# A change to a kernel

A Trainium2 kernel in Tile for eight cores. Each change is traced through the code before it is run; then its result is given, and at the end why.

## The inputs

From the reference program:

~~~python
D_MODEL = 1024
BATCH = 1
SEQ = 512
DEPTH = 2
CTX_LEN = 256
GRID_W = 64
N_EVEN = (DEPTH + 1) // 2
N_ODD = DEPTH // 2
EPS = 1e-6
RET_HEADS = 4
RET_HEAD_DIM = D_MODEL // 8
RET_W = RET_HEADS * RET_HEAD_DIM
RET_CHUNK = 128
ROPE_BASE = 10000.0
ROPE_PAIRS = (RET_HEAD_DIM // 8, 3 * RET_HEAD_DIM // 16, 3 * RET_HEAD_DIM // 16)
CONV_CH = D_MODEL // 2
CONV_K = 31
EVEN_IN = 4 * RET_W + 2 * CONV_CH
EVEN_MIX = RET_W + CONV_CH
POOL_CH = D_MODEL // 2
POOL_WINDOWS = (2, 4, 8, 16)
POOL_GROUPS = len(POOL_WINDOWS)
POOL_GC = POOL_CH // POOL_GROUPS
SG_CH = D_MODEL // 2
SG_GROUPS = 4
SG_GC = SG_CH // SG_GROUPS
SG_CHUNK = 128
ODD_IN = POOL_CH + 2 * SG_CH
ODD_MIX = POOL_CH + SG_CH
D_FF = ((8 * D_MODEL // 3 + 255) // 256) * 256
kernel_name = 'hybrid_retention_conformer_pool_gmlp_prefix_dit'
_first_inputs = setup_float32
_narrow_inputs = setup_float32
~~~

The reference program's inputs, by name, type and shape, before any split over the cores:

~~~text
x: bfloat16 [1, 512, 1024]
c: bfloat16 [1, 1024]
ctx: bfloat16 [1, 256, 1024]
c_ctx: bfloat16 [1024]
ada_w: bfloat16 [2, 1024, 6144]
ada_b: bfloat16 [2, 6144]
norm_w: bfloat16 [2, 2, 1024]
even_w_in: bfloat16 [1, 1024, 3072]
even_w_out: bfloat16 [1, 1024, 1024]
ret_decay_logit: bfloat16 [1, 2, 4]
conv_dw_w: bfloat16 [1, 31, 512]
conv_ln_w: bfloat16 [1, 512]
conv_ln_b: bfloat16 [1, 512]
odd_w_in: bfloat16 [1, 1024, 1536]
odd_w_out: bfloat16 [1, 1024, 1024]
pool_w: bfloat16 [1, 4, 128, 128]
pool_scale: bfloat16 [1, 512]
sg_ln_w: bfloat16 [1, 512]
sg_ln_b: bfloat16 [1, 512]
sg_w: bfloat16 [1, 4, 128, 128]
sg_b: bfloat16 [1, 4, 128]
ffn_w_gate: bfloat16 [2, 1024, 2816]
ffn_w_up: bfloat16 [2, 1024, 2816]
ffn_w_down: bfloat16 [2, 2816, 1024]
final_norm_w: bfloat16 [1024]
~~~

## The kernel

This version passes the check below. Parts that the changes do not touch are left out, as marked.

~~~python
import numpy as np
import ml_dtypes
import concourse.bass as bass
from concourse import mybir
BF = mybir.dt.bfloat16
F32 = mybir.dt.float32
AF = mybir.ActivationFunctionType
OP = mybir.AluOpType
G = [list(range(8))]
ALL = ("core_a", "core_b", "hbm")
EPS = 1e-6
POOL_WINDOWS = (2, 4, 8, 16)
def input_shard_spec():
    return {
        "ffn_w_gate": (None, None, ALL),
        "ffn_w_up": (None, None, ALL),
        "ffn_w_down": (None, ALL, None),
    }
def _rope_tables():
    l, lc = 512, 256
    pairs = (16, 24, 24)
    t = np.arange(l)
    xs = (np.full(l, float(lc)), (t // 64).astype(np.float64), (t % 64).astype(np.float64))
    cs = (np.arange(lc).astype(np.float64), np.zeros(lc), np.zeros(lc))
    def ang(ps):
        out = []
        for p, n in zip(ps, pairs):
            freq = 10000.0 ** (-np.arange(n) / n)
            out.append(p[:, None] * freq[None, :])
        return np.concatenate(out, axis=1)
# ... lines 31 to 35 left out
def _pool_tables():
    L = 512
    A = np.zeros((4, L, L))
# ... lines 39 to 56 left out
def kernel(tc, ins, outs):
    nc = tc.nc
    V, A, GP, PE, SP = nc.vector, nc.scalar, nc.gpsimd, nc.tensor, nc.sync
# ... lines 60 to 74 left out
    ET = mybir.EngineType
# ... lines 76 to 81 left out
    ):
        cur = [P]
        def T(shape, dt, name):
            return cur[0].tile(shape, dt, name=name)
        def TP(shape, dt, name):
            return P.tile(shape, dt, name=name)
        pctr = [0]
        def PS(shape, dt=F32, b=None):
            if b is None:
                b = pctr[0] % 7
                pctr[0] += 1
            return PSP.tile(shape, dt, name="ps", tag=f"ps{b}")
        def bank(b=None):
            return PS([128, 512], b=b)
        def dep(i, on):
            tc.add_manual_dep(i.ins, on.ins.name, mybir.DependencyInfo(mybir.DependencyClass.Sync, mybir.DependencyReason.DATA), reason="dma order")
        bulk = []
        depth = [3]
        gate_on = [None]
        def bload(t, src):
            i = SP.dma_start(out=t, in_=src)
            if len(bulk) >= depth[0]:
                dep(i, bulk[-depth[0]])
            if gate_on[0] is not None:
                dep(i, gate_on[0])
                gate_on[0] = None
            bulk.append(i)
            return i
        def act(out, in_, func, **kw):
            return A.activation(out=out, in_=in_, func=func, **kw)
        def tt(out, a, b, op):
            return V.tensor_tensor(out=out, in0=a, in1=b, op=op)
        def ts(out, a, s1, op0, s2=None, op1=None):
            if op1 is None:
                return V.tensor_scalar(out=out, in0=a, scalar1=s1, scalar2=None, op0=op0)
            return V.tensor_scalar(out=out, in0=a, scalar1=s1, scalar2=s2, op0=op0, op1=op1)
        def stt(out, a, s1, b, op0, op1, **kw):
            return V.scalar_tensor_tensor(out=out, in0=a, scalar=s1, in1=b, op0=op0, op1=op1, **kw)
        LNEXP = "natural_log_exp_and_others"
        epool = tc.sbuf_pool(name="early", bufs=1)
        cur[0] = epool.__enter__()
        big = T([128, 12, 1024], BF, "big")
        hT = T([128, 8, 768], BF, "hT")
        xt = big[:, 0:6, :]
        xn = big[:, 6:12, :]
        cvec = T([16, 128], BF, "cvec")
        vecA = T([34, 128], BF, "vecA")
        vecB = T([26, 128], BF, "vecB")
        idp = TP([128, 2, 128], BF, "idp")
        ident = idp[:, 0, :]
        permt = idp[:, 1, :]
        It = T([128, 896], F32, "It")
        xv = ins["x"][0].rearrange("(i p) d -> p i d", p=128)
        SP.dma_start(out=cvec[0:8, :], in_=ins["c"].rearrange("o (k p) -> (o k) p", p=128))
        SP.dma_start(out=cvec[8:16, :], in_=ins["c_ctx"].rearrange("(k p) -> k p", p=128))
        SP.dma_start(out=idp[:], in_=ident_d[:])
        SP.dma_start(out=xt[:, 0:2, :], in_=xv[:, 0:2, :])
        GP.iota(It[:], pattern=[[1, 896]], base=-384, channel_multiplier=0, allow_small_or_imprecise_dtypes=True)
        A.preload_act_table_set(LNEXP)
        epst = TP([128, 1], F32, "epst")
        onet = TP([128, 1], F32, "onet")
        ones = TP([128, 128], BF, "ones")
        junk = TP([128, 512], BF, "junk")
# ... lines 145 to 148 left out
        wbank = WPS.tile([128, 512], F32, name="wbank")
        def warm(n):
            for _ in range(n):
                PE.matmul(wbank[:], lhsT=ones[:], rhs=junk[:], start=True, stop=True)
        pid = nc.partition_id()
# ... lines 154 to 166 left out
        ada0a = T([128, 8, 256], BF, "ada0a")
        SP.dma_start(out=ada0a[:], in_=adak[0][:, :, bass.ds(pid * 256, 256)])
        SP.dma_start(out=basec[:], in_=base_d[bass.ds(pid, 1)].rearrange("o p f -> (o p) f"))
        bulk.append(SP.dma_start(out=xt[:, 2:4, :], in_=xv[:, 2:4, :]))
        GP.dma_start(out=cw[0:16, 0:64], in_=ins["conv_dw_w"][0][0:16, bass.ds(pid * 64, 64)])
        GP.dma_start(out=cw[0:15, 64:128], in_=ins["conv_dw_w"][0][16:31, bass.ds(pid * 64, 64)])
        GP.dma_start(out=vecB[0:4, :], in_=ins["pool_scale"].rearrange("o (k p) -> (o k) p", p=128))
        GP.dma_start(out=vecB[4:8, :], in_=ins["sg_ln_w"].rearrange("o (k p) -> (o k) p", p=128))
        GP.dma_start(out=vecB[8:12, :], in_=adab[0][bass.ds(pid * 4 + 16, 4), :])
        GP.dma_start(out=vecB[12:18, :], in_=adab[1][bass.ds(pid * 6, 6), :])
        GP.dma_start(out=vecB[18:22, :], in_=ins["conv_ln_w"].rearrange("o (k p) -> (o k) p", p=128))
        GP.dma_start(out=vecB[22:26, :], in_=ins["conv_ln_b"].rearrange("o (k p) -> (o k) p", p=128))
        ewi = ins["even_w_in"][0].rearrange("(k p) n -> p k n", p=128)
        wab = T([128, 8, 128], BF, "wab")
        wk = T([128, 8, 128], BF, "wk")
        wq = T([128, 8, 128], BF, "wq")
        wv = T([128, 8, 128], BF, "wv")
        wgg = T([128, 8, 128], BF, "wgg")
        ktab = T([128, 2, 768], BF, "ktab")
        xo = T([64, 1024], BF, "xo")
        ada0b = T([128, 8, 512], BF, "ada0b")
        ewo = T([128, 8, 1024], BF, "ewo")
        ada1 = T([128, 8, 768], BF, "ada1")
        sgw = T([64, 4, 128], BF, "sgw")
        def loads_1():
            bload(wab[:, :, 0:64], ewi[:, :, bass.ds(pid * 64 + 2048, 64)])
            bload(wab[:, :, 64:128], ewi[:, :, bass.ds(pid * 64 + 2560, 64)])
            bload(wk[:], ewi[:, :, bass.ds(hd * 128 + 512, 128)])
# ... lines 195 to 208 left out
            bload(sgw[:], ins["sg_w"][0].rearrange("g q p -> q g p")[bass.ds(sh * 64, 64), :, :])
        def load_ffn(i, part=None, prev=None):
            al = TP if i == 0 else T
            if part in (None, 0):
                wg_ = al([128, 8, 352], BF, f"fwg{i}")
                wu_ = al([128, 8, 352], BF, f"fwu{i}")
                wd_ = al([128, 3, 1024], BF, f"fwd{i}")
            else:
                wg_, wu_, wd_ = prev
            for hf in range(2):
                for w_, nm in ((wg_, "ffn_w_gate"), (wu_, "ffn_w_up")):
                    if part in (None, hf):
                        bload(w_[:, 4 * hf:4 * hf + 4], ins[nm][i].rearrange("(k p) n -> p k n", p=128)[:, 4 * hf:4 * hf + 4])
            if part in (None, 1):
                bload(wd_[:, 0:2, :], ins["ffn_w_down"][i][0:256, :].rearrange("(k p) n -> p k n", p=128))
                bload(wd_[0:96, 2, :], ins["ffn_w_down"][i][256:352, :])
            return wg_, wu_, wd_
        def sigm(t, w):
            act(t, t, AF.Exp, scale=-1.0)
            act(t, t, AF.Ln, bias=w)
            act(t, t, AF.Exp, scale=-1.0)
# ... lines 230 to 234 left out
        V.tensor_copy(out=cs[:], in_=cps[:])
# ... lines 236 to 239 left out
        V.reciprocal(out=ce[:], in_=ce[:])
# ... lines 241 to 245 left out
        vA = TP([128, 34], F32, "vA")
# ... lines 247 to 250 left out
        def sq_act(i):
            act(sqj[:], xt[:, i, :], AF.Square, accum_out=ssq[:, i:i + 1])
        def sq_dve(i):
            stt(sqv[:], xt[:, i, :], 1.0, xt[:, i, :], OP.mult, OP.mult, accum_out=ssq[:, i:i + 1])
        def rst_of(i):
            act(rst[:, i:i + 2], ssq[:, i:i + 2], AF.Ln, scale=1.0 / 1024, bias=epst[:])
            act(rst[:, i:i + 2], rst[:, i:i + 2], AF.Exp, scale=-0.5)
        def xnorm(i):
            ts(xn[:, i, :], xt[:, i, :], rst[:, i:i + 1], OP.mult)
# ... lines 260 to 269 left out
        V.tensor_copy(out=lgt[:], in_=lgb16[:])
# ... lines 271 to 283 left out
        V.tensor_copy(out=vA[:], in_=vAp[:])
# ... lines 285 to 294 left out
        ffn0 = load_ffn(0, 0)
        with tc.collective(replica_groups=G, shared_outs=[modA[:]], sems=1) as cc:
            inc = cc.remote_dma_broadcast_einops(modA[:], modAs[:], remote_sem=cc.sems[0], repeat="R p j v -> S p R j v")
            cc.wait_inc(cc.sems[0], inc, acquire=[modA[:]])
        tpb = [PS([128, 2, 512], BF, b=3 + j) for j in range(4)]
        def xT(k, i):
            PE.transpose(tpb[k // 2][:, k % 2, 128 * i:128 * i + 128], xn[:, i, 128 * k:128 * k + 128], ident)
# ... lines 302 to 308 left out
        GP.tensor_tensor(out=Dc[:], in0=c1[:], in1=c2[:], op=OP.add)
# ... lines 310 to 314 left out
        V.tensor_copy(out=cwT[:], in_=cwps[:])
        cdg = T([128, 16, 64], BF, "cdg")
        GP.tensor_tensor(out=cdg[:], in0=i2[:].unsqueeze(1).to_broadcast([128, 16, 64]), in1=cwT[:].unsqueeze(2).to_broadcast([128, 16, 64]), op=OP.mult)
# ... lines 318 to 340 left out
        def hqv(k):
            return hq[:, k, :, bass.ds(sh, 1), :].rearrange("p S o i -> p S (o i)")
        def v32(t):
            return t.rearrange("p (S i) -> p S i", i=32)
# ... lines 345 to 366 left out
        V.tensor_copy(out=U2[64:128, 0:511], in_=U2[0:64, 16:527])
# ... lines 368 to 388 left out
        def qtv(a):
            return ktv[:, a, :, bass.ds(sh, 1), :].rearrange("p S o i -> p S (o i)")
# ... lines 391 to 402 left out
        with tc.collective(replica_groups=G, shared_outs=[crecv[:]], sems=1) as cc:
            inc = cc.remote_dma_broadcast_einops(crecv[:], csend[:].rearrange("p (S t) -> p S t", t=64), remote_sem=cc.sems[0], rearrange="R p S t -> S p R t")
            cc.wait_inc(cc.sems[0], inc, acquire=[crecv[:]])
        for k in range(8):
            if k % 2 == 0:
# ... lines 408 to 410 left out
        def dview(j):
            src, s0 = (Ds, 384 - 128 * j) if j < 4 else (Dc, 128 - 128 * (j - 4))
            return src[:, s0:s0 + 512].rearrange("p (s u) -> p s u", u=64)[:, :, 0:32]
        vsb = T([128, 6, 128], BF, "vsb")
        ssb = T([128, 6, 256], BF, "ssb")
        def vmm(hf):
            vp_ = PS([128, 3, 128], b=5 if hf == 0 else 0)
            for i in range(3):
                for k in range(8):
                    c0 = (3 * hf + i) * 128
                    PE.matmul(vp_[:, i, :], lhsT=hT[:, k, c0:c0 + 128], rhs=wv[:, k, :], start=(k == 0), stop=(k == 7))
            return vp_
        def score(jj, b):
            sp_ = PS([128, 2, 256], b=b)
            for u in range(2):
                j = 2 * jj + u
                PE.matmul(sp_[:, u, :], lhsT=kro[:, 128 * j:128 * j + 128], rhs=qro[:], start=True, stop=True)
            return sp_
        def smul(jj, sp_):
            for u in range(2):
                j = 2 * jj + u
                tt(v32(ssb[:, j, :]), v32(sp_[:, u, :]), dview(j), OP.mult)
# ... lines 433 to 451 left out
        cce = T([64, 8, 64], F32, "cce")
        tt(cce[:], crecv[:], cmu[:].unsqueeze(1).to_broadcast([64, 8, 64]), OP.subtract)
        csq = T([64, 8, 64], BF, "csq")
        act(csq[:], cce[:], AF.Square)
        smul(1, s1_)
        act(vsb[:, 3:6, :], vp1[:], AF.Copy)
        s2_ = score(2, 6)
        cst2 = PS([64, 64], b=1)
        for r in range(8):
            PE.matmul(cst2[:], lhsT=ones[0:64, 0:64], rhs=csq[:, r, :], start=(r == 0), stop=(r == 7))
        crs = T([64, 64], F32, "crs")
        act(crs[:], cst2[:], AF.Ln, scale=1.0 / 512, bias=epst[0:64, :])
        act(crs[:], crs[:], AF.Exp, scale=-0.5)
        vBp = PS([128, 26], BF, b=5)
        PE.transpose(vBp[:], vecB[:], ident[0:26, 0:26])
        vB = TP([128, 26], F32, "vB")
        def mods(name, w, nb, vrow, b=None):
            p_ = PS([128, nb], b=b)
            for j in range(nb):
                for k in range(8):
                    PE.matmul(p_[:, j:j + 1], lhsT=w[:, k, 128 * j:128 * j + 128], rhs=scT[:, k, 0:1], start=(k == 0), stop=(k == 7))
            s_ = T([128, nb], F32, name + "s")
            tt(s_[:], p_[:], vB[:, vrow:vrow + nb], OP.add)
            d_ = TP([128, 8, nb], F32, name)
            with tc.collective(replica_groups=G, shared_outs=[d_[:]], sems=1) as cc:
                inc = cc.remote_dma_broadcast_einops(d_[:], s_[:], remote_sem=cc.sems[0], repeat="R p j -> S p R j")
                cc.wait_inc(cc.sems[0], inc, acquire=[d_[:]])
            return d_[:].rearrange("p r j -> p (r j)")
        V.tensor_copy(out=vB[:], in_=vBp[:])
        smul(2, s2_)
        mB = mods("modB", ada0b, 4, 8, b=4)
# ... lines 483 to 495 left out
        yr = T([128, 256], F32, "yr")
        act(yr[:], y2[:], AF.Ln, scale=1.0 / 128, bias=epst[:])
        act(yr[:], yr[:], AF.Exp, scale=-0.5)
        rsend = T([128, 8, 32], BF, "rsend")
        tt(cpk[:], cpk[:], vB[:, 18:22].unsqueeze(2).to_broadcast([128, 4, 64]), OP.mult)
        ri = tt(rsend[:].rearrange("p S i -> p (S i)"), yg[:], yr[:], OP.mult)
        mixT = T([128, 8, 64], BF, "mixT")
        rrecv = T([128, 8, 32], BF, "rrecv")
        with tc.collective(replica_groups=G, shared_outs=[rrecv[:]], sems=1) as cc:
            inc = cc.remote_dma_broadcast_einops(rrecv[:], rsend[:], remote_sem=cc.sems[0], rearrange="R p S t -> S p R t")
            cc.wait_inc(cc.sems[0], inc, acquire=[rrecv[:]])
        rrv = rrecv[:].rearrange("p (h s) i -> p h (s i)", s=2)
        gate_on[0] = ri
        load_ffn(0, 1, ffn0)
        mC = mods("modC", ada1, 6, 12, b=2)
        wtp = PS([64, 8, 64], BF, b=5)
        for g in range(4):
            for b in range(2):
                PE.transpose(wtp[:, 2 * g + b, :], sgw[:, g, 64 * b:64 * b + 64], ident[0:64, 0:64])
        wT = TP([64, 8, 64], BF, "wT")
        tt(cpk[:], cpk[:], vB[:, 22:26].unsqueeze(2).to_broadcast([128, 4, 64]), OP.add)
        csg = T([128, 4, 64], F32, "csg")
        ts(csg[:], cpk[:], -40.0, OP.max)
        sigm(csg[:], onet[:])
        xops = PS([128, 8, 64], BF, b=3)
        for k in range(8):
            PE.transpose(xops[:, k, :], xo[:, 128 * k:128 * k + 128], ident[0:64, 0:64])
        x0 = TP([128, 8, 64], F32, "x0")
        act(x0[:], xops[:], AF.Copy)
        tt(mixT[:, 4:8, :], cpk[:], csg[:], OP.mult)
        V.tensor_copy(out=mixT[:, 0:4, :], in_=rrv)
        V.tensor_copy(out=wT[:], in_=wtp[:])
        def scale_vec(name, sc, nw):
            a = T([128, 8], F32, name)
            ts(a[:], sc, 1.0, OP.add)
            tt(a[:], a[:], nw, OP.mult)
            return a
        def bc(v, n, w=64):
            return v.unsqueeze(2).to_broadcast([128, n, w])
        def norm_begin(name, b):
            return PS([128, 65], b=b), P.tile([128, 8, 64], BF, name=name + "sq", tag="nsq")
        def norm_mm(st):
            for k in range(8):
                PE.matmul(st[0][:, 0:64], lhsT=ones[:], rhs=st[1][:, k, :], start=(k == 0), stop=(k == 7))
        def proj_first(w, rhs, ks, bks):
            ops_ = [PS([128, 4, 64], b=b) for b in bks]
            for n, k in enumerate(ks):
                for d in range(8):
                    PE.matmul(ops_[d // 4][:, d % 4, :], lhsT=w[:, k, 128 * d:128 * d + 128], rhs=rhs[:, k, :], start=(n == 0 and d % 4 == 0), stop=False, skip_group_check=True)
            return ops_
        def proj_second(name, ops_, w, rhs, ks, gate, xin, Av, b):
            x1 = TP([128, 8, 64], F32, name)
            xA = P.tile([128, 8, 64], BF, name=name + "A", tag="xA")
            st = norm_begin(name, b)
            for hh in range(2):
                for d in range(4 * hh, 4 * hh + 4):
                    for n, k in enumerate(ks):
                        PE.matmul(ops_[hh][:, d % 4, :], lhsT=w[:, k, 128 * d:128 * d + 128], rhs=rhs[:, k, :], start=False, stop=(n == 3 and d % 4 == 3), skip_group_check=True)
            for hh in range(2):
                a, b = 4 * hh, 4 * hh + 4
                for d in range(a, b):
                    stt(x1[:, d, :], ops_[hh][:, d % 4, :], gate[:, d:d + 1], xin[:, d, :], OP.mult, OP.add)
                tt(xA[:, a:b, :], x1[:, a:b, :], bc(Av[:, a:b], 4), OP.mult)
                act(st[1][:, a:b, :], x1[:, a:b, :], AF.Square)
            norm_mm(st)
            return x1, xA, st
        def ffn(l, xA, st, Bv, gate, wts, then, early, late):
            wg_, wu_, wd_ = wts
            FB = [(0, 128), (128, 128), (256, 96)]
            hall = cur[0].tile([128, 8, 8, 64], BF, name=f"hall{l}", tag="hall")
            rall = cur[0].tile([128, 8, 64], F32, name=f"rall{l}", tag="rall")
            rs = P.tile([128, 64], F32, name=f"rs{l}", tag="rs")
            bb = T([128, 8], BF, f"bb{l}")
            V.tensor_copy(out=bb[:], in_=Bv)
            act(rs[:], st[0][:, 0:64], AF.Ln, scale=1.0 / 1024, bias=epst[:])
            ri_ = act(rs[:], rs[:], AF.Exp, scale=-0.5)
            A.preload_act_table_set("silu_and_others")
            if then is not None:
                gate_on[0] = ri_
                then()
            with tc.collective(replica_groups=G, shared_outs=[hall[:], rall[:]], sems=3) as cc:
                for q in range(2):
                    inc = cc.remote_dma_broadcast_einops(hall[:, 4 * q:4 * q + 4], xA[:, 4 * q:4 * q + 4, :], remote_sem=cc.sems[q], repeat="R p k t -> S p k R t")
                    cc.wait_inc(cc.sems[q], inc, acquire=[hall[:, 4 * q:4 * q + 4]])
                inc = cc.remote_dma_broadcast_einops(rall[:], rs[:], remote_sem=cc.sems[2], repeat="R p t -> S p R t")
                cc.wait_inc(cc.sems[2], inc, acquire=[rall[:]])
            rv = rall[:].rearrange("p r t -> p (r t)")
            warm(3)
            bps = PS([128, 6], b=6)
            for f, (f0, fn) in enumerate(FB):
                for u, w in enumerate((wg_, wu_)):
                    for k in range(8):
                        PE.matmul(bps[0:fn, 2 * f + u:2 * f + u + 1], lhsT=w[:, k, f0:f0 + fn], rhs=bb[:, k:k + 1], start=(k == 0), stop=(k == 7))
            bs = T([128, 6], F32, f"bs{l}")
            V.tensor_copy(out=bs[:, 0:4], in_=bps[:, 0:4])
            V.tensor_copy(out=bs[0:96, 4:6], in_=bps[0:96, 4:6])
            if early is not None:
                early()
            warm(3)
            banks = [[bank(2 * f + u) for u in range(2)] for f in range(3)]
            for q in range(2):
                for f, (f0, fn) in enumerate(FB):
                    for u, w in enumerate((wg_, wu_)):
                        for k in range(4 * q, 4 * q + 4):
                            PE.matmul(banks[f][u][0:fn, :], lhsT=w[:, k, f0:f0 + fn], rhs=hall[:, k].rearrange("p r t -> p (r t)"), start=(k == 0), stop=(k == 7))
            hid = cur[0].tile([128, 3, 512], BF, name=f"hid{l}", tag="hid")
            sl = cur[0].tile([128, 3, 512], BF, name=f"sl{l}", tag="sl")
            g1 = cur[0].tile([128, 3, 512], F32, name=f"g1{l}", tag="g1")
            u1 = cur[0].tile([128, 3, 512], F32, name=f"u1{l}", tag="u1")
            for f, (f0, fn) in enumerate(FB):
                tt(g1[0:fn, f, :], banks[f][0][0:fn, :], rv[0:fn], OP.mult)
                act(sl[0:fn, f, :], g1[0:fn, f, :], AF.Silu, bias=bs[0:fn, 2 * f:2 * f + 1])
                tt(u1[0:fn, f, :], banks[f][1][0:fn, :], rv[0:fn], OP.mult)
                stt(hid[0:fn, f, :], u1[0:fn, f, :], bs[0:fn, 2 * f + 1:2 * f + 2], sl[0:fn, f, :], OP.add, OP.mult)
            A.preload_act_table_set(LNEXP)
            rss = cur[0].tile([128, 8, 512], BF, name=f"rss{l}", tag="rss")
            PIECES = [(0, 2), (2, 4), (4, 6), (6, 7), (7, 8)]
            rsr = [cur[0].tile([128, 8, b - a, 64], BF, name=f"rsr{l}_{a}", tag=f"rsr{a}") for a, b in PIECES]
            dn = {}
            def d01(ds_):
                for d in ds_:
                    dn[d] = bank(d if d < 6 else d - 6)
                    for f in range(2):
                        PE.matmul(dn[d][:], lhsT=wd_[:, f, 128 * d:128 * d + 128], rhs=hid[:, f, :], start=(f == 0), stop=False)
            d01(range(0, 4))
            with tc.collective(replica_groups=G, shared_outs=[r[:] for r in rsr], sems=5) as cc:
                for pc, (a, b) in enumerate(PIECES):
                    if pc > 1:
                        d01(range(a, b))
                    for d in range(a, b):
                        PE.matmul(dn[d][:], lhsT=wd_[0:96, 2, 128 * d:128 * d + 128], rhs=hid[0:96, 2, :], start=False, stop=True)
                    if b - a == 2:
                        act(rss[:, a, :], dn[a][:], AF.Copy, scale=gate[:, a:a + 1])
                        li = ts(rss[:, a + 1, :], dn[a + 1][:], gate[:, a + 1:a + 2], OP.mult)
                    elif a % 2 == 0:
                        act(rss[:, a, :], dn[a][:], AF.Copy, scale=gate[:, a:a + 1])
                    else:
                        li = ts(rss[:, a, :], dn[a][:], gate[:, a:a + 1], OP.mult)
                    inc = cc.remote_dma_broadcast_einops(rsr[pc][:], rss[:, a:b].rearrange("p d (S t) -> p d S t", t=64), remote_sem=cc.sems[pc], rearrange="R p d S t -> S p R d t")
                    cc.wait_inc(cc.sems[pc], inc, acquire=[rsr[pc][:]])
                    if pc == 2 and late is not None:
                        late()
            return PIECES, rsr, li
        ops0 = proj_first(ewo, mixT, (4, 5, 6, 7), (0, 1))
        A01 = scale_vec("A01", mB[:, 16:24], vA[:, 8:16])
        x1, xA, st = proj_second("x1", ops0, ewo, mixT, (0, 1, 2, 3), mB[:, 0:8], x0, A01, 6)
        epool.__exit__(None, None, None)
        lpool = tc.sbuf_pool(name="late", bufs=1, reuse_waits="tile")
        cur[0] = lpool.__enter__()
        owi = T([128, 8, 1536], BF, "owi")
        owo = T([128, 8, 1024], BF, "owo")
        owik = ins["odd_w_in"][0].rearrange("(k p) n -> p k n", p=128)
        owok = ins["odd_w_out"][0].rearrange("(k p) n -> p k n", p=128)
        sgbr = T([1, 4, 64], BF, "sgbr")
        sglnb = T([1, 512], BF, "sglnb")
        plw = T([128, 4, 128], BF, "plw")
        pown = T([64, 4, 64], BF, "pown")
        phalo = T([8, 2, 4, 64], BF, "phalo")
        fwb = T([64, 1024], BF, "fwb")
        def loads_2():
            for k in range(0, 8, 2):
                bload(owi[:, k:k + 2, :], owik[:, k:k + 2, :])
            bload(sgbr[:], ins["sg_b"][0].rearrange("(o g) q -> o g q", o=1)[:, :, bass.ds(sh * 64, 64)])
            bload(sglnb[:], ins["sg_ln_b"][:, :])
        def loads_3():
            bload(plw[:], ins["pool_w"][0].rearrange("g c d -> c g d"))
            bload(pown[:], own_d[bass.ds(pid, 1)].rearrange("o p g t -> (o p) g t"))
            bload(phalo[:], halo_d[bass.ds(pid, 1)].rearrange("o p s g t -> (o p) s g t"))
            for k in (0, 2, 4, 6):
                bload(owo[:, k:k + 2, :], owok[:, k:k + 2, :])
        brow = T([1, 8, 192], BF, "brow")
        bbm = T([128, 8], BF, "bbm")
        rws = T([1, 4, 64], BF, "rws")
        def early0():
            V.tensor_copy(out=bbm[:], in_=mC[:, 0:8])
            rwp = PS([1, 4, 64], b=6)
            for g in range(4):
                for b in range(2):
                    PE.matmul(rwp[:, g, :], lhsT=ones[0:64, 0:1], rhs=wT[:, 2 * g + b, :], start=(b == 0), stop=(b == 1))
            V.tensor_copy(out=rws[:], in_=rwp[:])
        def late0():
            brp = PS([1, 192], b=6)
            for k in range(8):
                PE.matmul(brp[:], lhsT=bbm[:, k:k + 1], rhs=owi[:, k, bass.ds(pid * 192, 192)], start=(k == 0), stop=(k == 7))
            brs = T([1, 192], BF, "brs")
            V.tensor_copy(out=brs[:], in_=brp[:])
            box["brs"] = brs
        box = {}
        PCS, rsr, li = ffn(0, xA, st, mB[:, 8:16], mB[:, 24:32], ffn0, loads_2, early0, late0)
        brs = box["brs"]
        with tc.collective(replica_groups=G, shared_outs=[brow[:]], sems=1) as cc:
            inc = cc.remote_dma_broadcast_einops(brow[:], brs[:], remote_sem=cc.sems[0], repeat="R p f -> S p R f")
            cc.wait_inc(cc.sems[0], inc, acquire=[brow[:]])
        browv = brow[:].rearrange("o r f -> o (r f)")
        gate_on[0] = li
        loads_3()
        ffn1 = load_ffn(1)
        bload(fwb[:], ins["final_norm_w"].rearrange("(o d) -> o d", o=1).to_broadcast([64, 1024]))
        A10 = scale_vec("A10", mC[:, 8:16], vA[:, 16:24])
        A11 = scale_vec("A11", mC[:, 32:40], vA[:, 24:32])
        x2 = TP([128, 8, 64], F32, "x2")
        h1 = P.tile([128, 8, 64], BF, name="h1", tag="xA")
        st = norm_begin("x2", 6)
        sbk = {}
        def sums(pc):
            a, b = PCS[pc]
            sbk[pc] = PS([128, b - a, 64], b=2 + pc % 2)
            for r in range(8):
                PE.matmul(sbk[pc][:], lhsT=ident, rhs=rsr[pc][:, r], start=(r == 0), stop=(r == 7))
        def xpc(pc):
            a, b = PCS[pc]
            tt(x2[:, a:b, :], sbk[pc][:], x1[:, a:b, :], OP.add)
            tt(h1[:, a:b, :], x2[:, a:b, :], bc(A10[:, a:b], b - a), OP.mult)
            act(st[1][:, a:b, :], x2[:, a:b, :], AF.Square)
        pp = PS([64, 512], b=4)
        vp = PS([64, 512], b=5)
        upb = {}
        def inp(pc):
            a, b = PCS[pc]
            if pc == 0:
                upb[0] = PS([128, 4, 64], b=0)
            for k in range(a, b):
                PE.matmul(pp[:], lhsT=h1[:, k, :], rhs=owi[:, k, 0:512], start=(k == 0), stop=False)
                PE.matmul(vp[:], lhsT=h1[:, k, :], rhs=owi[:, k, 1024:1536], start=(k == 0), stop=False)
                for c in range(4):
                    PE.matmul(upb[0][:, c, :], lhsT=owi[:, k, 512 + 128 * c:640 + 128 * c], rhs=h1[:, k, :], start=(k == 0 and c == 0), stop=False, skip_group_check=True)
        sums(0)
        xpc(0)
        for pc in range(1, 5):
            sums(pc)
            xpc(pc)
            inp(pc - 1)
        inp(4)
        up = upb[0]
        norm_mm(st)
        PE.matmul(st[0][:, 64:65], lhsT=junk[:, 0:128], rhs=ones[:, 0:1], start=True, stop=False)
        for k in range(8):
            PE.matmul(st[0][0:64, 64:65], lhsT=st[1][:, k, :], rhs=ones[:, 0:1], start=False, stop=False, skip_group_check=True)
        PE.matmul(st[0][:, 64:65], lhsT=junk[:, 0:128], rhs=ones[:, 0:1], start=False, stop=True)
        tps = PS([128, 4, 64], b=1)
        for g in range(4):
            PE.matmul(tps[:, g, :], lhsT=sglnb[:, 128 * g:128 * g + 128], rhs=rws[:, g, :], start=True, stop=False)
            PE.matmul(tps[:, g, :], lhsT=ones[0:1, :], rhs=sgbr[:, g, :], start=False, stop=True)
        rsl = T([128, 65], F32, "rsl")
        rsx = T([128, 65], F32, "rsx")
# ... lines 741 to 757 left out
        pcs = T([64, 512], BF, "pcs")
        ts(pcs[:], pp[:], rsT, OP.mult)
        bst = T([64, 6], F32, "bst")
        bag = T([64, 2], F32, "bag")
        V.bn_stats(out=bst[:], in_=vg[:])
        V.bn_aggr(out=bag[:], in_=bst[:])
        vms = T([64, 2], F32, "vms")
        act(vms[:, 1:2], bag[:, 1:2], AF.Ln, bias=epst[0:64, :])
        act(vms[:, 1:2], vms[:, 1:2], AF.Exp, scale=-0.5)
        ts(vms[:, 0:1], bag[:, 0:1], -1.0, OP.mult)
        uw = T([128, 4, 64], F32, "uw")
        utt = T([128, 4, 64], F32, "utt")
        vall = T([64, 8, 512], BF, "vall")
        vst = T([64, 8, 2], F32, "vst")
        hL = T([8, 8, 512], BF, "hL")
        hR = T([8, 8, 512], BF, "hR")
        with tc.collective(replica_groups=G, shared_outs=[vall[:], hL[:], hR[:], vst[:]], sems=4) as cc:
            for i, (dst, src) in enumerate(((hL[:], pcs[56:64, :]), (hR[:], pcs[0:8, :]), (vall[:], vg[:]), (vst[:], vms[:]))):
                inc = cc.remote_dma_broadcast_einops(dst, src, remote_sem=cc.sems[i], repeat="R p f -> S p R f")
                cc.wait_inc(cc.sems[i], inc, acquire=[dst])
        tt(utt[:], uT[:], tps[:], OP.mult)
        tt(uw[:], uT[:], vB[:, 4:8].unsqueeze(2).to_broadcast([128, 4, 64]), OP.mult)
        mix1 = T([128, 8, 64], BF, "mix1")
        mp = PS([128, 4, 64], b=0)
# ... lines 782 to 793 left out
        ops1 = proj_first(owo, mix1, (0, 1, 2, 3), (3, 4))
        vsel = T([64, 2, 2], F32, "vsel")
        V.tensor_copy(out=vsel[:], in_=vst[:, bass.ds(hd * 2, 2), :])
# ... lines 797 to 799 left out
        for b in range(2):
            ts(wTs[:, b], wTv[:, :, b, :], vsel[:, b, 1:2], OP.mult)
            ts(mub[:, b], ones[0:64, :], vsel[:, b, 0:1], OP.mult)
        gp_ = PS([128, 4, 64], b=5)
        for g in range(4):
            for b in range(2):
                PE.matmul(gp_[:, g, :], lhsT=vall[:, bass.ds(hd * 2 + b, 1), 128 * g:128 * g + 128].rearrange("p o f -> p (o f)"), rhs=wTs[:, b, g, :], start=(b == 0), stop=False)
                PE.matmul(gp_[:, g, :], lhsT=mub[:, b], rhs=wTs[:, b, g, :], start=False, stop=(b == 1))
        tt(uw[:], gp_[:], uw[:], OP.mult)
        tt(mix1[:, 4:8, :], uw[:], utt[:], OP.add)
        x3, xA, st = proj_second("x3", ops1, owo, mix1, (4, 5, 6, 7), mC[:, 16:24], x2, A11, 6)
        xh = T([128, 8, 64], BF, "xh")
        xl = T([128, 8, 64], BF, "xl")
        def early1():
            V.tensor_copy(out=xh[:], in_=x3[:])
            tt(xl[:], x3[:], xh[:], OP.subtract)
        PCS, rsr, li = ffn(1, xA, st, mC[:, 24:32], mC[:, 40:48], ffn1, None, early1, None)
        fps = [PS([64, 512], b=2), PS([64, 512], b=3)]
        fss = T([64, 2], F32, "fss")
        fj = T([64, 512], BF, "fj")
        def fo(d):
            return fps[d // 4][:, 128 * (d % 4):128 * (d % 4) + 128]
        for pc, (a, b) in enumerate(PCS):
            for d in range(a, b):
                PE.matmul(fo(d), lhsT=xh[:, d, :], rhs=ident, start=True, stop=False)
                PE.matmul(fo(d), lhsT=xl[:, d, :], rhs=ident, start=False, stop=False)
                for r in range(8):
                    PE.matmul(fo(d), lhsT=rsr[pc][:, r, d - a, :], rhs=ident, start=False, stop=(r == 7))
            if b == 4 or b == 8:
                act(fj[:], fps[b // 4 - 1][:], AF.Square, accum_out=fss[:, b // 4 - 1:b // 4])
        fr = T([64, 1], F32, "fr")
        tt(fr[:], fss[:, 0:1], fss[:, 1:2], OP.add)
        act(fr[:], fr[:], AF.Ln, scale=1.0 / 1024, bias=epst[0:64, :])
        act(fr[:], fr[:], AF.Exp, scale=-0.5)
        ys = T([64, 2, 512], BF, "ys")
        yall = T([64, 2, 8, 512], BF, "yall")
        for q in range(2):
            stt(ys[:, q, :], fps[q][:], fr[:], fwb[:, 512 * q:512 * q + 512], OP.mult, OP.mult)
        with tc.collective(replica_groups=G, shared_outs=[yall[:]], sems=2) as cc:
            for q in range(2):
                inc = cc.remote_dma_broadcast_einops(yall[:, q], ys[:, q, :], remote_sem=cc.sems[q], repeat="R p f -> S p R f")
                cc.wait_inc(cc.sems[q], inc, acquire=[yall[:, q]])
        for q in range(2):
            SP.dma_start(out=out[0].rearrange("(r p) d -> p r d", p=64)[:, :, 512 * q:512 * q + 512], in_=yall[:, q])
        lpool.__exit__(None, None, None)
~~~

## The check

Each version is built for the chip and then run in the instruction-level simulator with its race detector on. The run must end, and the outputs must be finite and agree with the reference within bounds. A version can fail by a data race, a semaphore race, a deadlock, NaN or inf, wrong values, a read of memory that it has not written, or a refusal by the build. The simulator fills memory that was never written with NaN and refuses most reads of bytes that still belong to an earlier tile. Tile gives a tile its slot at its first write; tiles of one tag take their slots in the order in which the code first writes them, while other ready work may be reordered; a deadlock over slots is found when the kernel is built. The race detector takes semaphore waits and drains, with what follows from them, as order. Queue order serves between TensorE's matmuls and transposes, except in the row-tile case below; on another engine it does not order a compute instruction's write after an earlier compute instruction's read, whatever the distance. It also counts as data races, when nothing orders them, two engines on one PSUM bank and 32-partition quadrant, reads included; two matmuls from different row tiles of one tiling mode into one bank and quadrant; and two Pool instructions in which different Q7 cores both read or both write the same 16 partitions, the cores being counted from each operand's start partition. A wait on an engine's compute instruction covers its earlier compute instructions. Most reads of SBUF or PSUM bytes last written under another tensor's name are refused, padding included.

## Change 1, to the kernel above

~~~diff
--- before.py
+++ after.py
@@ -126,7 +126,7 @@
         xn = big[:, 6:12, :]
         cvec = T([16, 128], BF, "cvec")
         vecA = T([34, 128], BF, "vecA")
-        vecB = T([26, 128], BF, "vecB")
+        vecB = T([34, 128], BF, "vecB")
         idp = TP([128, 2, 128], BF, "idp")
         ident = idp[:, 0, :]
         permt = idp[:, 1, :]
@@ -176,6 +176,7 @@
         GP.dma_start(out=vecB[12:18, :], in_=adab[1][bass.ds(pid * 6, 6), :])
         GP.dma_start(out=vecB[18:22, :], in_=ins["conv_ln_w"].rearrange("o (k p) -> (o k) p", p=128))
         GP.dma_start(out=vecB[22:26, :], in_=ins["conv_ln_b"].rearrange("o (k p) -> (o k) p", p=128))
+        GP.dma_start(out=vecB[26:34, :], in_=ins["final_norm_w"].rearrange("(k p) -> k p", p=128))
         ewi = ins["even_w_in"][0].rearrange("(k p) n -> p k n", p=128)
         wab = T([128, 8, 128], BF, "wab")
         wk = T([128, 8, 128], BF, "wk")
@@ -462,9 +463,9 @@
         crs = T([64, 64], F32, "crs")
         act(crs[:], cst2[:], AF.Ln, scale=1.0 / 512, bias=epst[0:64, :])
         act(crs[:], crs[:], AF.Exp, scale=-0.5)
-        vBp = PS([128, 26], BF, b=5)
-        PE.transpose(vBp[:], vecB[:], ident[0:26, 0:26])
-        vB = TP([128, 26], F32, "vB")
+        vBp = PS([128, 34], BF, b=5)
+        PE.transpose(vBp[:], vecB[:], ident[0:34, 0:34])
+        vB = TP([128, 34], F32, "vB")
         def mods(name, w, nb, vrow, b=None):
             p_ = PS([128, nb], b=b)
             for j in range(nb):
@@ -507,12 +508,6 @@
         rrv = rrecv[:].rearrange("p (h s) i -> p h (s i)", s=2)
         gate_on[0] = ri
         load_ffn(0, 1, ffn0)
-        mC = mods("modC", ada1, 6, 12, b=2)
-        wtp = PS([64, 8, 64], BF, b=5)
-        for g in range(4):
-            for b in range(2):
-                PE.transpose(wtp[:, 2 * g + b, :], sgw[:, g, 64 * b:64 * b + 64], ident[0:64, 0:64])
-        wT = TP([64, 8, 64], BF, "wT")
         tt(cpk[:], cpk[:], vB[:, 22:26].unsqueeze(2).to_broadcast([128, 4, 64]), OP.add)
         csg = T([128, 4, 64], F32, "csg")
         ts(csg[:], cpk[:], -40.0, OP.max)
@@ -524,7 +519,6 @@
         act(x0[:], xops[:], AF.Copy)
         tt(mixT[:, 4:8, :], cpk[:], csg[:], OP.mult)
         V.tensor_copy(out=mixT[:, 0:4, :], in_=rrv)
-        V.tensor_copy(out=wT[:], in_=wtp[:])
         def scale_vec(name, sc, nw):
             a = T([128, 8], F32, name)
             ts(a[:], sc, 1.0, OP.add)
@@ -543,7 +537,7 @@
                 for d in range(8):
                     PE.matmul(ops_[d // 4][:, d % 4, :], lhsT=w[:, k, 128 * d:128 * d + 128], rhs=rhs[:, k, :], start=(n == 0 and d % 4 == 0), stop=False, skip_group_check=True)
             return ops_
-        def proj_second(name, ops_, w, rhs, ks, gate, xin, Av, b):
+        def proj_second(name, ops_, w, rhs, ks, gate, xin, Av, b, bias):
             x1 = TP([128, 8, 64], F32, name)
             xA = P.tile([128, 8, 64], BF, name=name + "A", tag="xA")
             st = norm_begin(name, b)
@@ -557,16 +551,33 @@
                     stt(x1[:, d, :], ops_[hh][:, d % 4, :], gate[:, d:d + 1], xin[:, d, :], OP.mult, OP.add)
                 tt(xA[:, a:b, :], x1[:, a:b, :], bc(Av[:, a:b], 4), OP.mult)
                 act(st[1][:, a:b, :], x1[:, a:b, :], AF.Square)
+            fin = bias()
             norm_mm(st)
+            fin()
             return x1, xA, st
-        def ffn(l, xA, st, Bv, gate, wts, then, early, late):
+        FB = [(0, 128), (128, 128), (256, 96)]
+        def ffn_bias(l, wts, Bv):
             wg_, wu_, wd_ = wts
-            FB = [(0, 128), (128, 128), (256, 96)]
+            bb = T([128, 8], BF, f"bb{l}")
+            bs = T([128, 6], F32, f"bs{l}")
+            def prep():
+                V.tensor_copy(out=bb[:], in_=Bv)
+            def run():
+                bps = PS([128, 6], b=2)
+                for f, (f0, fn) in enumerate(FB):
+                    for u, w in enumerate((wg_, wu_)):
+                        for k in range(8):
+                            PE.matmul(bps[0:fn, 2 * f + u:2 * f + u + 1], lhsT=w[:, k, f0:f0 + fn], rhs=bb[:, k:k + 1], start=(k == 0), stop=(k == 7))
+                def fin():
+                    V.tensor_copy(out=bs[:, 0:4], in_=bps[:, 0:4])
+                    V.tensor_copy(out=bs[0:96, 4:6], in_=bps[0:96, 4:6])
+                return fin
+            return bs, prep, run
+        def ffn(l, xA, st, bs, gate, wts, then, early):
+            wg_, wu_, wd_ = wts
             hall = cur[0].tile([128, 8, 8, 64], BF, name=f"hall{l}", tag="hall")
             rall = cur[0].tile([128, 8, 64], F32, name=f"rall{l}", tag="rall")
             rs = P.tile([128, 64], F32, name=f"rs{l}", tag="rs")
-            bb = T([128, 8], BF, f"bb{l}")
-            V.tensor_copy(out=bb[:], in_=Bv)
             act(rs[:], st[0][:, 0:64], AF.Ln, scale=1.0 / 1024, bias=epst[:])
             ri_ = act(rs[:], rs[:], AF.Exp, scale=-0.5)
             A.preload_act_table_set("silu_and_others")
@@ -580,18 +591,7 @@
                 inc = cc.remote_dma_broadcast_einops(rall[:], rs[:], remote_sem=cc.sems[2], repeat="R p t -> S p R t")
                 cc.wait_inc(cc.sems[2], inc, acquire=[rall[:]])
             rv = rall[:].rearrange("p r t -> p (r t)")
-            warm(3)
-            bps = PS([128, 6], b=6)
-            for f, (f0, fn) in enumerate(FB):
-                for u, w in enumerate((wg_, wu_)):
-                    for k in range(8):
-                        PE.matmul(bps[0:fn, 2 * f + u:2 * f + u + 1], lhsT=w[:, k, f0:f0 + fn], rhs=bb[:, k:k + 1], start=(k == 0), stop=(k == 7))
-            bs = T([128, 6], F32, f"bs{l}")
-            V.tensor_copy(out=bs[:, 0:4], in_=bps[:, 0:4])
-            V.tensor_copy(out=bs[0:96, 4:6], in_=bps[0:96, 4:6])
-            if early is not None:
-                early()
-            warm(3)
+            early()
             banks = [[bank(2 * f + u) for u in range(2)] for f in range(3)]
             for q in range(2):
                 for f, (f0, fn) in enumerate(FB):
@@ -633,12 +633,19 @@
                         li = ts(rss[:, a, :], dn[a][:], gate[:, a:a + 1], OP.mult)
                     inc = cc.remote_dma_broadcast_einops(rsr[pc][:], rss[:, a:b].rearrange("p d (S t) -> p d S t", t=64), remote_sem=cc.sems[pc], rearrange="R p d S t -> S p R d t")
                     cc.wait_inc(cc.sems[pc], inc, acquire=[rsr[pc][:]])
-                    if pc == 2 and late is not None:
-                        late()
             return PIECES, rsr, li
         ops0 = proj_first(ewo, mixT, (4, 5, 6, 7), (0, 1))
         A01 = scale_vec("A01", mB[:, 16:24], vA[:, 8:16])
-        x1, xA, st = proj_second("x1", ops0, ewo, mixT, (0, 1, 2, 3), mB[:, 0:8], x0, A01, 6)
+        bs0, prep0, run0 = ffn_bias(0, ffn0, mB[:, 8:16])
+        prep0()
+        x1, xA, st = proj_second("x1", ops0, ewo, mixT, (0, 1, 2, 3), mB[:, 0:8], x0, A01, 6, run0)
+        mC = mods("modC", ada1, 6, 12, b=4)
+        wtp = PS([64, 8, 64], BF, b=5)
+        for g in range(4):
+            for b in range(2):
+                PE.transpose(wtp[:, 2 * g + b, :], sgw[:, g, 64 * b:64 * b + 64], ident[0:64, 0:64])
+        wT = TP([64, 8, 64], BF, "wT")
+        V.tensor_copy(out=wT[:], in_=wtp[:])
         epool.__exit__(None, None, None)
         lpool = tc.sbuf_pool(name="late", bufs=1, reuse_waits="tile")
         cur[0] = lpool.__enter__()
@@ -651,7 +658,6 @@
         plw = T([128, 4, 128], BF, "plw")
         pown = T([64, 4, 64], BF, "pown")
         phalo = T([8, 2, 4, 64], BF, "phalo")
-        fwb = T([64, 1024], BF, "fwb")
         def loads_2():
             for k in range(0, 8, 2):
                 bload(owi[:, k:k + 2, :], owik[:, k:k + 2, :])
@@ -666,42 +672,32 @@
         brow = T([1, 8, 192], BF, "brow")
         bbm = T([128, 8], BF, "bbm")
         rws = T([1, 4, 64], BF, "rws")
+        A10 = T([128, 8], F32, "A10")
+        A11 = T([128, 8], F32, "A11")
+        rwp = {}
         def early0():
+            pass
+        def early0b():
             V.tensor_copy(out=bbm[:], in_=mC[:, 0:8])
-            rwp = PS([1, 4, 64], b=6)
-            for g in range(4):
-                for b in range(2):
-                    PE.matmul(rwp[:, g, :], lhsT=ones[0:64, 0:1], rhs=wT[:, 2 * g + b, :], start=(b == 0), stop=(b == 1))
-            V.tensor_copy(out=rws[:], in_=rwp[:])
-        def late0():
-            brp = PS([1, 192], b=6)
-            for k in range(8):
-                PE.matmul(brp[:], lhsT=bbm[:, k:k + 1], rhs=owi[:, k, bass.ds(pid * 192, 192)], start=(k == 0), stop=(k == 7))
-            brs = T([1, 192], BF, "brs")
-            V.tensor_copy(out=brs[:], in_=brp[:])
-            box["brs"] = brs
-        box = {}
-        PCS, rsr, li = ffn(0, xA, st, mB[:, 8:16], mB[:, 24:32], ffn0, loads_2, early0, late0)
-        brs = box["brs"]
-        with tc.collective(replica_groups=G, shared_outs=[brow[:]], sems=1) as cc:
-            inc = cc.remote_dma_broadcast_einops(brow[:], brs[:], remote_sem=cc.sems[0], repeat="R p f -> S p R f")
-            cc.wait_inc(cc.sems[0], inc, acquire=[brow[:]])
+            for a_, i_, v_ in ((A10, 8, 16), (A11, 32, 24)):
+                ts(a_[:], mC[:, i_:i_ + 8], 1.0, OP.add)
+                tt(a_[:], a_[:], vA[:, v_:v_ + 8], OP.mult)
+        PCS, rsr, li = ffn(0, xA, st, bs0, mB[:, 24:32], ffn0, loads_2, early0b)
         browv = brow[:].rearrange("o r f -> o (r f)")
         gate_on[0] = li
         loads_3()
-        ffn1 = load_ffn(1)
-        bload(fwb[:], ins["final_norm_w"].rearrange("(o d) -> o d", o=1).to_broadcast([64, 1024]))
-        A10 = scale_vec("A10", mC[:, 8:16], vA[:, 16:24])
-        A11 = scale_vec("A11", mC[:, 32:40], vA[:, 24:32])
         x2 = TP([128, 8, 64], F32, "x2")
         h1 = P.tile([128, 8, 64], BF, name="h1", tag="xA")
-        st = norm_begin("x2", 6)
         sbk = {}
         def sums(pc):
             a, b = PCS[pc]
-            sbk[pc] = PS([128, b - a, 64], b=2 + pc % 2)
-            for r in range(8):
-                PE.matmul(sbk[pc][:], lhsT=ident, rhs=rsr[pc][:, r], start=(r == 0), stop=(r == 7))
+            if pc == 1:
+                sbk[pc] = PS([128, b - a, 64], b=3)
+                for r in range(8):
+                    PE.matmul(sbk[pc][:], lhsT=ident, rhs=rsr[pc][:, r], start=(r == 0), stop=(r == 7))
+            else:
+                sbk[pc] = T([128, b - a, 64], F32, f"sred{pc}")
+                V.tensor_reduce(out=sbk[pc][:].rearrange("p d t -> p (d t)"), in_=rsr[pc][:].rearrange("p r d t -> p (d t) r"), axis=mybir.AxisListType.X, op=OP.add)
         def xpc(pc):
             a, b = PCS[pc]
             tt(x2[:, a:b, :], sbk[pc][:], x1[:, a:b, :], OP.add)
@@ -719,13 +715,24 @@
                 PE.matmul(vp[:], lhsT=h1[:, k, :], rhs=owi[:, k, 1024:1536], start=(k == 0), stop=False)
                 for c in range(4):
                     PE.matmul(upb[0][:, c, :], lhsT=owi[:, k, 512 + 128 * c:640 + 128 * c], rhs=h1[:, k, :], start=(k == 0 and c == 0), stop=False, skip_group_check=True)
-        sums(0)
-        xpc(0)
-        for pc in range(1, 5):
+        brp = PS([1, 192], b=6)
+        for k in range(8):
+            PE.matmul(brp[:], lhsT=bbm[:, k:k + 1], rhs=owi[:, k, bass.ds(pid * 192, 192)], start=(k == 0), stop=(k == 7))
+        rwp = PS([1, 4, 64], b=2)
+        for g in range(4):
+            for b in range(2):
+                PE.matmul(rwp[:, g, :], lhsT=ones[0:64, 0:1], rhs=wT[:, 2 * g + b, :], start=(b == 0), stop=(b == 1))
+        brs = T([1, 192], BF, "brs")
+        act(brs[:], brp[:], AF.Copy)
+        act(rws[:], rwp[:], AF.Copy)
+        with tc.collective(replica_groups=G, shared_outs=[brow[:]], sems=1) as cc:
+            inc = cc.remote_dma_broadcast_einops(brow[:], brs[:], remote_sem=cc.sems[0], repeat="R p f -> S p R f")
+            cc.wait_inc(cc.sems[0], inc, acquire=[brow[:]])
+        st = norm_begin("x2", 6)
+        for pc in range(5):
             sums(pc)
             xpc(pc)
-            inp(pc - 1)
-        inp(4)
+            inp(pc)
         up = upb[0]
         norm_mm(st)
         PE.matmul(st[0][:, 64:65], lhsT=junk[:, 0:128], rhs=ones[:, 0:1], start=True, stop=False)
@@ -764,7 +771,8 @@
         vms = T([64, 2], F32, "vms")
         act(vms[:, 1:2], bag[:, 1:2], AF.Ln, bias=epst[0:64, :])
         act(vms[:, 1:2], vms[:, 1:2], AF.Exp, scale=-0.5)
-        ts(vms[:, 0:1], bag[:, 0:1], -1.0, OP.mult)
+        gate_on[0] = ts(vms[:, 0:1], bag[:, 0:1], -1.0, OP.mult)
+        ffn1 = load_ffn(1)
         uw = T([128, 4, 64], F32, "uw")
         utt = T([128, 4, 64], F32, "utt")
         vall = T([64, 8, 512], BF, "vall")
@@ -807,34 +815,40 @@
                 PE.matmul(gp_[:, g, :], lhsT=mub[:, b], rhs=wTs[:, b, g, :], start=False, stop=(b == 1))
         tt(uw[:], gp_[:], uw[:], OP.mult)
         tt(mix1[:, 4:8, :], uw[:], utt[:], OP.add)
-        x3, xA, st = proj_second("x3", ops1, owo, mix1, (4, 5, 6, 7), mC[:, 16:24], x2, A11, 6)
-        xh = T([128, 8, 64], BF, "xh")
-        xl = T([128, 8, 64], BF, "xl")
+        bs1, prep1, run1 = ffn_bias(1, ffn1, mC[:, 24:32])
+        prep1()
+        x3, xA, st = proj_second("x3", ops1, owo, mix1, (4, 5, 6, 7), mC[:, 16:24], x2, A11, 6, run1)
+        fwv = T([128, 8], F32, "fwv")
         def early1():
-            V.tensor_copy(out=xh[:], in_=x3[:])
-            tt(xl[:], x3[:], xh[:], OP.subtract)
-        PCS, rsr, li = ffn(1, xA, st, mC[:, 24:32], mC[:, 40:48], ffn1, None, early1, None)
-        fps = [PS([64, 512], b=2), PS([64, 512], b=3)]
-        fss = T([64, 2], F32, "fss")
-        fj = T([64, 512], BF, "fj")
-        def fo(d):
-            return fps[d // 4][:, 128 * (d % 4):128 * (d % 4) + 128]
+            V.tensor_copy(out=fwv[:], in_=vB[:, 26:34])
+        PCS, rsr, li = ffn(1, xA, st, bs1, mC[:, 40:48], ffn1, None, early1)
+        x4 = T([128, 8, 64], F32, "x4")
+        yw = T([128, 8, 64], BF, "yw")
+        sq4 = T([128, 8, 64], BF, "sq4")
+        rst4 = PS([64, 1], b=6)
+        ytp = [PS([64, 512], BF, b=b) for b in (4, 5)]
         for pc, (a, b) in enumerate(PCS):
+            if pc in (1, 3, 4):
+                sb_ = PS([128, b - a, 64], b=(2, 3)[pc % 2])
+                for r in range(8):
+                    PE.matmul(sb_[:], lhsT=ident, rhs=rsr[pc][:, r], start=(r == 0), stop=(r == 7))
+            else:
+                sb_ = T([128, b - a, 64], F32, f"sfin{pc}")
+                V.tensor_reduce(out=sb_[:].rearrange("p d t -> p (d t)"), in_=rsr[pc][:].rearrange("p r d t -> p (d t) r"), axis=mybir.AxisListType.X, op=OP.add)
+            tt(x4[:, a:b, :], sb_[:], x3[:, a:b, :], OP.add)
+            act(sq4[:, a:b, :], x4[:, a:b, :], AF.Square)
+            tt(yw[:, a:b, :], x4[:, a:b, :], bc(fwv[:, a:b], b - a), OP.mult)
             for d in range(a, b):
-                PE.matmul(fo(d), lhsT=xh[:, d, :], rhs=ident, start=True, stop=False)
-                PE.matmul(fo(d), lhsT=xl[:, d, :], rhs=ident, start=False, stop=False)
-                for r in range(8):
-                    PE.matmul(fo(d), lhsT=rsr[pc][:, r, d - a, :], rhs=ident, start=False, stop=(r == 7))
-            if b == 4 or b == 8:
-                act(fj[:], fps[b // 4 - 1][:], AF.Square, accum_out=fss[:, b // 4 - 1:b // 4])
+                PE.matmul(rst4[:], lhsT=sq4[:, d, :], rhs=ones[:, 0:1], start=(d == 0), stop=(d == 7))
+            for d in range(a, b):
+                PE.transpose(ytp[d // 4][:, 128 * (d % 4):128 * (d % 4) + 128], yw[:, d, :], ident)
         fr = T([64, 1], F32, "fr")
-        tt(fr[:], fss[:, 0:1], fss[:, 1:2], OP.add)
-        act(fr[:], fr[:], AF.Ln, scale=1.0 / 1024, bias=epst[0:64, :])
+        act(fr[:], rst4[:], AF.Ln, scale=1.0 / 1024, bias=epst[0:64, :])
         act(fr[:], fr[:], AF.Exp, scale=-0.5)
         ys = T([64, 2, 512], BF, "ys")
         yall = T([64, 2, 8, 512], BF, "yall")
-        for q in range(2):
-            stt(ys[:, q, :], fps[q][:], fr[:], fwb[:, 512 * q:512 * q + 512], OP.mult, OP.mult)
+        act(ys[:, 0, :], ytp[0][:], AF.Copy, scale=fr[:])
+        ts(ys[:, 1, :], ytp[1][:], fr[:], OP.mult)
         with tc.collective(replica_groups=G, shared_outs=[yall[:]], sems=2) as cc:
             for q in range(2):
                 inc = cc.remote_dma_broadcast_einops(yall[:, q], ys[:, q, :], remote_sem=cc.sems[q], repeat="R p f -> S p R f")
~~~

### Trace

**Step 1. The hunks in order.**
- `vecB`: 26 to 34 rows, with a Pool-queue DMA for rows 26:34.
- `vBp`/`vB`: 34 columns, bank 5.
- modC, `wtp`, `wT`: moved after `proj_second("x1")`; modC moves from bank 2 to bank 4.
- `proj_second`: takes `bias`, called before `norm_mm`, with `fin()` after it.
- `ffn_bias`: holds `bb`, `bs`, and `bps` in bank 2 (was 6).
- `ffn`: loses the bias block, both `warm(3)` and `late`.
- `fwb`: removed. `A10`/`A11` are written in `early0b`.
- `sums`: `V.tensor_reduce` for pieces 0, 2, 3, 4; bank 3 for piece 1.
- `brp` (bank 6), `rwp` (bank 2) and the brow collective: after ffn 0.
- `load_ffn(1)`: gated on the `vms` write.
- Tail: `x4`, `yw`, `sq4`, `rst4` (bank 6), `ytp` (banks 4, 5), `sb_` (banks 2, 3).

**Step 2. vecB.** Are all 34 rows written before the transpose? Destinations are 0:4, 4:8, 8:12, 12:18, 18:22, 22:26 and the new 26:34. `final_norm_w` has 1024 values, giving eight rows of 128. `ident[0:34, 0:34]` is 34 square, and the output is [128, 34] bf16, an even unit-step run as the PSUM page of the Trainium skill wants for a 2-byte transpose. `vA` already has 34 columns. Row indices 8, 12, 18 and 22 are unchanged. Closed.

**Step 3. modC and wT moved.** Who reads them between the old and new places? `proj_first`, A01 and x1 use mB and `ewo`, not mC or `wT`. The sources `ada1` and `sgw` are early-pool tiles, read before `epool.__exit__`; `d_` and `wT` are `TP`, so they survive it. `wT` is written by `V.tensor_copy(out=wT[:], in_=wtp[:])` and first read by `rwp`, much later. Bank 4 then goes mB, modC, ffn's `bank(4)`, in code order. Closed.

**Step 4. proj_second and the bias.** For x1 the accumulators use banks 0 and 1, the norm 6 and `bps` 2; for x3 they use 3 and 4, 6 and 2. No open accumulation shares `bps`'s bank. Within `bps`, column 0 runs k=0..7 with start at 0 and finishes before column 1 starts; the last columns, 4 and 5, write 96 rows. A later start clears bits but leaves finished data. `fin` copies columns 0:4 over 128 rows and 4:6 over 96, the rows read through `bs[0:fn, ...]`. `prep0()` writes `bb` before `run0`. The bias needs the gate and up weights of `ffn0` in full, and `load_ffn(0, 1, ffn0)` has issued their second halves. Could `fin` block PE? It is only a VectorE copy out of bank 2. Closed.

**Step 5. Lifetime of bs0.** `bs = T(...)` allocates from `cur[0]`, and at `ffn_bias(0, ...)` that is still `epool`. Then `epool.__exit__` runs, `lpool` opens, and `ffn(0, xA, st, bs0, ...)` reads `bias=bs[0:fn, 2 * f:2 * f + 1]`. Is this a read after its bytes were handed on?

The handle is created before the exit and read after it, while `lpool` has `reuse_waits="tile"`. Releases in Tile depend on all of a tile's accessors, which would put a late-pool write on those bytes behind these reads. A cycle would need bs0 to overlap something that must be written before its read: `hall`, `rall`, `g1`, `sl`.

Position, roughly: printed early tiles created before bs0 include big 24576, hT 12288, ewo 16384, ada1 12288, ada0b 8192, ada0a 4096, five 2048-byte weights, It 3584, ktab 3072, ssb 3072, xo, cce and cdg at 2048 each, and more, together well above 100 KiB. If pools lay tiles out in order of appearance, bs0 is near the end. Late tiles through `rsr` are owi 24576, owo 16384, small tiles about 7.6 KiB, hall 8192, rall 2048, hid and sl 6144, g1 and u1 12288, rss 8192, rsr 8192, about 90 KiB. What lies above is `ffn1`, `vall`, `hL`, `yall`, all first written after ffn 0. So no cycle shows under that layout. The layout is not printed, nor whether the builder rejects a handle after its pool closes. The suspicion stays open.

**Step 6. ffn 0 and early0b.** `early0b` writes `bbm`, `A10` and `A11` from mC and vA, both `TP`. Adding 1.0 and multiplying match `scale_vec`, with pairs (8,16) and (32,24) as before. `warm` wrote only `wbank`, which nothing printed reads. The two `warm(3)` carry no wait with them.

**Step 7. brp, rwp, brow.** Bank 6 order is x1's norm, `brp`, x2's norm: x1's norm is read by the `rs` activation, `brp` by `act(brs[:], brp[:], AF.Copy)`. Bank 2 goes `dn[2]`, then `rwp`, and later `bps` of layer 1. `bbm` and `owi` are written by `early0b` and `loads_2`. `rws` is written before `tps` reads it. brow's wait follows its broadcast and needs nothing later. No cycle.

**Step 8. sums by tensor_reduce.** Piece 0: `rsr[0]` is [128, 8, 2, 64]; `p (d t) r` is 128 by 128 by 8 with steps 1 and 128, staying inside the partition. Piece 2 is the same shape. Pieces 3 and 4 have width 1: 64 by 8, step 64. The output is F32, so there is no low-precision sum, and X reduces r. Piece 1 still uses the identity matmul, in bank 3 after `dn[3]`. `sbk` feeds the same `tt`. `inp(0)` now precedes `sums(1)`; `pp` and `vp` start at k=0 only, in banks 4 and 5. `upb` takes bank 0 after `dn[6]`, read by its `rss` activation. Correct.

**Step 9. load_ffn(1).** The gate is the VectorE write of `vms`, which does not need these weights. Weights are first read in `run1`, later in code. The DMA chain waits on older bulk loads, all independent of ffn 1. The part-filled `wd_` rows 96:128 are not read: the matmul takes `wd_[0:96, 2]`. Closed by that slice.

**Step 10. Tail.** `fwv` copies vB columns 26:34, so column k holds norm weights 128k..128k+127, matching x4's d. Piece 0 (SBUF sum) adds x3 and gives `yw`, `sq4`; piece 1 uses bank 3; piece 2 is SBUF; piece 3 uses bank 3 again after the `tt` read; piece 4 uses bank 2. `rst4` starts at d=0 and stops at d=7, alone in bank 6; the sum over 1024 squares lands per token on 64 rows. Transposes of [128, 64] go to [64, 128] bf16 at columns 0, 128, 256, 384: even, aligned, non-accumulating. `fr` is [64, 1] F32, legal as scale and as scalar. Reading bf16 PSUM is legal for both engines. The value is x4 · weight · rms inverse, the old formula, with one extra bf16 rounding.

**Step 11. Space.** Removed are fwb, xh, xl and fj, 5 KiB. Added are x4, yw, sq4 and the small sums, about 6.5 KiB. Growth is small; the total cannot be formed from the printed lines.

**Step 12. Weighing.** Arithmetic, banks and waits trace cleanly. The riskiest access is ffn 0's read of bs0 after its pool closed. A release that depends on every accessor orders any reuse behind it, and the estimated position collides with nothing needed earlier. If that fails, a deadlock or a refused read would come first. The forecast is a pass, with limited confidence.

Verdict before the run: it passes the check (chance of passing: 60 in 100).

### Result

The version deadlocked.

~~~text
concourse.bass_interp.DeadlockException: Deadlock detected!
Core 0, ins I-886, BassTilePoolBoundary (release boundary of pool early) from kernel.py::649 deadlocked waiting for instruction I-986, InstActivation from kernel.py::111 to complete in instruction I-886
Core 0, ins I-886, BassTilePoolBoundary (release boundary of pool early) from kernel.py::649 deadlocked waiting for instruction I-988, InstTensorScalarPtr from kernel.py::119 to complete in instruction I-886
Core 0, ins I-886, BassTilePoolBoundary (release boundary of pool early) from kernel.py::649 deadlocked waiting for instruction I-990, InstActivation from kernel.py::111 to complete in instruction I-886
Core 0, ins I-886, BassTilePoolBoundary (release boundary of pool early) from kernel.py::649 deadlocked waiting for instruction I-992, InstTensorScalarPtr from kernel.py::119 to complete in instruction I-886
Core 0, ins I-886, BassTilePoolBoundary (release boundary of pool early) from kernel.py::649 deadlocked waiting for instruction I-1805, BassTileRelease from test.py::541 to start in instruction I-886
Core 0, ins I-887, BassTilePoolBoundary (alloc boundary of pool late) from kernel.py::651 deadlocked waiting for instruction I-886, BassTilePoolBoundary (release boundary of pool early) from kernel.py::649 to start in instruction I-887
Core 0, ins I-908, InstD
~~~

## Trying a fix

Step 5 found the tile. Release boundary I-886 of pool early waits for activations I-986, I-990 and I-988, I-992 at line 119: readers of bs0 in ffn 0, traced after the exit, plus release I-1805. I-887, pool late, waits for I-886. `bs` needs a pool that stays open: `TP`.

~~~diff
--- before.py
+++ after.py
@@ -560,5 +560,5 @@
             wg_, wu_, wd_ = wts
             bb = T([128, 8], BF, f"bb{l}")
-            bs = T([128, 6], F32, f"bs{l}")
+            bs = TP([128, 6], F32, f"bs{l}")
             def prep():
                 V.tensor_copy(out=bb[:], in_=Bv)
~~~

With `TP`, bs0 lies in P, and no printed early tile is read after `epool.__exit__`: bb0, A01 and modC's `s_` have their last uses traced before it. The boundary then waits only for earlier work. P grows by two tiles of 24 bytes per partition before padding; its total is not printed. What the deadlock hid is the larger risk: the moved modC, the `tensor_reduce` sums, the tail's banks and the added bf16 rounding, all of which traced cleanly. Chance of passing: 80 in 100.

The patched version passed the check.

The run confirms that moving `bs` to `TP` removes the deadlock, and that the rest of change 1 passes beside it; the patched version was not run on a chip. The patch cures the fault for the check, adds no order and keeps all of the change. It gives up a little space in P. The bias of layer 1 did not need it, since bs1 is made and read while `lpool` is open.

## Why change 1 failed

The release boundary of a pool waits for every use of its tiles, and the late pool's alloc boundary waits for that release. The message names four of the six instructions in ffn 0 that read bs0, and a tile release. Here bs0's readers also use `g1`, `sl`, `u1` and `hid`, which are late-pool tiles. So the wait closes on itself, and no addresses enter it. Before the change `bs` was made inside `ffn`, when `cur[0]` was already `lpool`.

On a chip. The build stops while the instructions are being ordered, so no program exists and nothing reaches a chip.

The trace in hindsight. Step 5 found the right lines but tested the wrong thing. "A cycle would need bs0 to overlap something that must be written before its read" assumes that reuse is ordered address by address. The message shows a boundary for the whole pool ahead of the late pool, so the estimates of more than 100 KiB and about 90 KiB were irrelevant.

Step 12 then used "A release that depends on every accessor orders any reuse behind it" as reassurance. That dependence is half of the cycle, because the accessors themselves need late tiles.

Step 10 also miscounts, though this did not cause the failure. It gives "one extra bf16 rounding", but the new tail adds two: `yw` is rounded before the final scaling, and `sq4` rounds each square before the sum, which the old `accum_out` did not take from a bf16 tile.

The code pointed the other way. The other SBUF tiles in printed code that cross the exit are kept in P, among them `x1`, `vB`, `wT` and the modB and modC buffers `d_` by `TP`, and `xA` by `P.tile`. Step 3 noted this for `d_` and `wT`. In printed code bs0 alone was a `T` handle carried over, and the patched version brings it into line with the others.

To carry over. When a change moves a tile's creation ahead of a pool's `__exit__`, or a use of it behind that exit, list every use of that handle after the exit; a use that also needs tiles of the next pool, directly or through what it waits for, whose alloc boundary waits for the first pool's release, closes a cycle whatever the addresses.
